# A change to a kernel

A Trainium2 kernel in raw Bass. Each change is traced through the code before it is run; then its result is given, and at the end why.

## The inputs

From the reference program:

~~~python
D_MODEL = 2048
BATCH = 1
SEQ = 256
DEPTH = 1
ATT_HEADS = 16
ATT_KV_HEADS = 2
HEAD_DIM = 64
ATT_WIDTH = ATT_HEADS * HEAD_DIM
KV_WIDTH = ATT_KV_HEADS * HEAD_DIM
GROUP = ATT_HEADS // ATT_KV_HEADS
WINDOW = 128
BLOCK = 128
ROT_DIM = HEAD_DIM // 4
ROPE_THETA = 500000.0
HG_HEADS = 8
HG_EXPAND = 128
HG_HEAD_V = 128
HG_F_WIDTH = HG_HEADS * HG_EXPAND
HG_V_WIDTH = HG_HEADS * HG_HEAD_V
CHUNK = 64
N_LB = DEPTH + 1
FFN_HIDDEN = ((8 * D_MODEL // 3 + 255) // 256) * 256
N_MOD = 6
IN_COLS = ATT_WIDTH + 2 * KV_WIDTH + 2 * HG_F_WIDTH + 2 * HG_V_WIDTH + 2 * D_MODEL
EPS = 1e-6
MIX_WIDTH = D_MODEL
HEAD_DIM_2 = 128
ATTN_WIDTH = MIX_WIDTH // 2
ATTN_HEADS = ATTN_WIDTH // HEAD_DIM_2
POOL_WIDTH = MIX_WIDTH - ATTN_WIDTH
POOL_WINDOWS = (2, 4, 8, 16)
POOL_GROUPS = len(POOL_WINDOWS)
POOL_GROUP_WIDTH = POOL_WIDTH // POOL_GROUPS
IN_WIDTH = 3 * ATTN_WIDTH + POOL_WIDTH
MOBA_BLOCK = 256
MOBA_TOPK = 3
Q_CHUNK = 64
REL_BUCKETS = 32
REL_MAX_DIST = 1024
NEG = -1e30
def setup_inputs(seed=0):
    out = dict(first_inputs(seed))
    for name, value in second_inputs(seed + 1).items():
        if name != "x":
            out[name + "_2"] = value
    return out
def setup_inputs(seed=0):
    import zlib
    import numpy as np
    out = dict(_drawn_inputs(seed))
    spreads = {}
    factors = {'attn_sinks': 2.972,
     'hg_lower_bounds': 3.87,
     'hg_norm': 3.149,
     'attn_norm_g_2': 5.415,
     'q_norm_g_2': 8.0,
     'k_norm_g_2': 8.0,
     'ffn_norm_g_2': 4.986,
     'conv_b_2': 8.0}
    for name, (base, spread) in spreads.items():
        noise = np.random.default_rng([zlib.crc32(name.encode()), seed]).standard_normal(out[name].shape)
        drawn = base * np.exp(spread * noise) if base else spread * noise
        out[name] = __import__('jax').numpy.asarray(drawn.astype(out[name].dtype))
    for name, factor in factors.items():
        out[name] = (out[name] * factor).astype(out[name].dtype)
    return out
~~~

## The kernel

This version passes the check below. Parts that the changes do not touch are left out, as marked.

~~~python
import math
import numpy as np
import concourse.bass as bass
from concourse import mybir
from contextlib import ExitStack
F32 = mybir.dt.float32
R32 = mybir.dt.float32r
BF16 = mybir.dt.bfloat16
I32 = mybir.dt.int32
ALU = mybir.AluOpType
ACT = mybir.ActivationFunctionType
AX = mybir.AxisListType
ds = bass.ds
P = 128
S = 256
D = 2048
DT = D // P
HEADS1, KV1, HD1 = 16, 2, 64
ROT = HD1 // 4
THETA = 500000.0
HGH = 8
CH = 64
LEVELS = (32, 16, 8, 4, 2, 1)
HID = 5632
HIDT = HID // P
HEADS2 = 8
BUCKETS, MAX_DIST = 32, 1024
WINDOWS = (2, 4, 8, 16)
EPS = 1e-6
NEG = -1e30
TINY = 1e-19
KC = 4
CW = 256
RING = 4
# ... lines 35 to 40 stand in the diff
                  ("g_post_ffn", DT), ("sinks", HEADS1), ("lb0", HGH), ("lb1", HGH), ("hg_norm", 1),
                  ("attn_norm_g_2", DT), ("q_norm_g_2", 1), ("k_norm_g_2", 1), ("pool_scale_2", 8),
                  ("ffn_norm_g_2", DT), ("conv_w_2", 3 * 2 * HIDT), ("conv_b_2", 2 * HIDT)):
    PAR[_name] = (_n, _n + _w)
    _n += _w
NPAR = _n
CON = {}
_n = 0
for _name, _w in (("ident", P), ("flip", P), ("rope_swap", P), ("kv_pick", 2 * P),
                  ("inv_freq", 1), ("band_mask", 3 * P), ("chunk_scan", S)):
    CON[_name] = (_n, _n + _w)
    _n += _w
NCON = _n
HANKEL_W = 3 * P
def constants():
    con = np.zeros((P, NCON), np.float32)
    p = np.arange(P)
    def put(name, a):
        con[:, CON[name][0]:CON[name][1]] = a.reshape(P, -1)
    put("ident", np.eye(P))
    put("flip", np.eye(P)[::-1])
# ... lines 62 to 91 left out
    scan = np.ones((P, S))
# ... lines 93 to 103 left out
class Job:
    def __init__(self, name, iters, groups, ada=()):
        self.name, self.iters, self.groups, self.ada = name, iters, groups, list(ada)
        self.chunks = [g[2] // KC for g in groups]
        self.offs = [sum(self.chunks[:n]) for n in range(len(groups))]
        self.n = sum(self.chunks)
# ... lines 110 to 112 left out
        self.at = [p + sum(a < p for a in self.ada) for p in range(self.n)]
        assert iters == 1 or (self.per % RING == 0 and self.n % RING == 0 and len(groups) % 2 == 0)
    def ada_at(self, k):
        p = self.ada[k]
        return self.at[p] + 1 + (k - self.ada.index(p))
def two_block_kernel(nc, xT, params, cons, level_in, count_in, hot_in, rel_bias, pos, w_ada, w_in, w_attn, w_hgrn, w_out,
                     w_ffn_in, w_ffn_out, w_in2, pool_w, w_out2, w_up, w_down, out, stop_after=None):
    ctx = ExitStack()
    with ctx:
# ... lines 122 to 132 left out
        par = place("par", [P, NPAR])
        con = place("con", [P, NCON])
        ones = place("ones", [P, P])
# ... lines 136 to 140 left out
        mod = place("mod", [P, 6 * DT])
        coef = place("coef", [P, 4, DT])
# ... lines 143 to 149 left out
        X = place("X", [P, DT, 2 * S], R32)
        mx, mx1, negm, den, es = [place(n, [P, 2, 4]) for n in ("mx", "mx1", "negm", "den", "es")]
        lbc = place("lbc", [P, 6, HGH])
        REG = cursor[0]
        KB = 1024
        first_acc = place("first_acc", [P, 2, ADA_CB], at=REG)
        stage = [place(f"stage{n}", [P, ADA_CB], at=REG + ((8 + 4 * n) if n < 8 else (56 + 4 * n)) * KB)
                 for n in range(STAGES)]
# ... lines 158 to 215 left out
                                              ("negm2", [P, 2, 4], F32), ("den2", [P, 2, 4], F32))
        PW = S + 16
        dve_pads = seq(REG + 80 * KB, *[(n, [P, 2, PW], F32) for n in ("pa", "pb_", "pc")])
        pool_pads = seq(REG + 68 * KB, *[(n, [P, 2, PW], F32) for n in ("ga", "gb", "gc")])
        pwt = place("pwt", [P, 4, 2, S], at=REG + 60 * KB)
        pful = place("pful", [P, 8, S], at=REG + 68 * KB)
        hank_dram = nc.dram_tensor("hank_dram", (HEADS2, HANKEL_W), F32, kind="Internal")
        psg = ctx.enter_context(nc.psum_tensor("psg", [P, 4, 512], F32))
        pss = ctx.enter_context(nc.psum_tensor("pss", [P, 4, 512], F32))
        def sem(name):
            return ctx.enter_context(nc.semaphore(name))
        landed = [sem(f"landed{n}") for n in range(RING)]
        raw_used = sem("raw_used")
        hi_ready = sem("hi_ready")
        pe_chunk = sem("pe_chunk")
        half_ready = sem("half_ready")
        ps_free = sem("ps_free")
        par_in, con_in, x_in, misc_in = sem("par_in"), sem("con_in"), sem("x_in"), sem("misc_in")
        ones_set = sem("ones_set")
        x_back = sem("x_back")
# ... lines 236 to 242 stand in the diff
        gate_ready, full_ready, fhi_ready, opnd_ready = sem("gate_ready"), sem("full_ready"), sem("fhi_ready"), sem("opnd_ready")
        sq_ready, ss_ready, rs_ready, nrm_full, nrm_hi, nrm_out = [sem(n) for n in
            ("sq_ready", "ss_ready", "rs_ready", "nrm_full", "nrm_hi", "nrm_out")]
        y_ready = sem("y_ready")
        out_done = sem("out_done")
        S1 = {n: sem("a1_" + n) for n in ("trig", "tab", "swap", "kr", "dup", "dupo", "vt", "vo", "qswap", "qr",
                                          "s", "mx", "e", "es", "pn", "pt", "pto", "pv", "hi", "lo", "kv_now", "step")}
        SH = {n: sem("hg_" + n) for n in ("act", "prep", "ln", "cp", "d", "exp", "pr", "vt", "vo", "sa", "sb", "ma", "mb",
                                          "sc", "sco", "o", "oo", "sq", "ss", "rs", "full", "hi", "lo", "lbm", "lbe")}
        S2 = {n: sem("a2_" + n) for n in ("sq", "ss", "rs", "qk", "vt", "vo", "row", "rowo", "dr", "hk", "s", "mx", "e",
                                          "pn", "pt", "pto", "pv", "ao", "hi", "lo", "mix", "mixp", "step", "pw", "pwm", "pfu", "phi", "plo")}
        gate_half, level_ld = sem("gate_half"), sem("level_ld")
        local, hl, mul_done, add_done, cmid = [sem(n) for n in ("dve_local", "hg_local", "mul_done", "add_done", "cmid")]
        SC = {n: sem("cv_" + n) for n in ("zero", "aff", "acc")}
        def col(i, c0, step):
            return c0 + i * step
        def wide(W, k0, kt, c0, step=0):
            return (W.rearrange("(k p) n -> p k n", p=P), k0, kt, c0, step)
        GATE_A, GATE_H = NP1 * P, NP1 * P + D
        def spread(n):
# ... lines 263 to 285 left out
        ADA_FIRST = 4
        r, h, G, m = RING, 0, 0, ADA_FIRST
        for n, j in enumerate(jobs):
            j.r0, j.h0, j.G0, j.m0 = r, h, G, m
            j.next = jobs[n + 1] if n + 1 < len(jobs) else None
            j.prev = jobs[n - 1] if n else None
            r += j.iters * j.per
            h += j.iters * j.n
            G += j.iters * len(j.groups)
            m += j.iters if j.ada else 0
        J = {j.name: j for j in jobs}
        def landing(j, i, k):
            return j.r0 + i * j.per + k
        def slot_of(j, k):
            return (j.r0 + k) % RING
        def landed_at(j, i, k):
            return 16 * ((j.r0 + k) // RING + 1) + i * (16 * j.per // RING)
        def ahead(j, i, p, final):
            q = p + RING
            if q < j.n:
                return j, i, q
# ... lines 307 to 312 stand in the diff
            if q >= RING:
                return landing(j, i, j.at[q - RING])
            if not is_first(i):
                return landing(j, i - 1, j.at[j.n - RING + q])
            if j.prev is None:
                return q
            return landing(j.prev, j.prev.iters - 1, j.prev.at[j.prev.n - RING + q])
        def group_no(j, i, g):
            return j.G0 + i * len(j.groups) + g
        def bank_of(j, g):
            return 2 * ((j.G0 + g) % 2)
        def chunks_done(j, i, g):
            return j.h0 + i * j.n + j.offs[g] + j.chunks[g]
        def sums_done(j, i, g):
            return group_no(j, i, g) + 2
        def all_sums(j):
            return sums_done(j, j.iters - 1, len(j.groups) - 1)
        def w_src(j, i, q):
            g, c = j.where[q]
            W, k0, kt, c0, step = j.groups[g]
            return W[:, k0 + c * KC:k0 + (c + 1) * KC, ds(c0 + i * step, CW)]
# ... lines 334 to 356 left out
        if stop_after is not None:
            RUN = RUN[:RUN.index(stop_after) + 1] if stop_after in RUN else []
# ... lines 359 to 368 left out
        def pooled(eng, step, g, pads):
# ... lines 370 to 374 left out
            src, dst, width = a, b, 1
            for _ in range(g + 1):
                step(eng.tensor_tensor(dst[:, :, 2 * width - 1:], src[:, :, 2 * width - 1:],
                                       src[:, :, width - 1:PW - width], ALU.add))
                src, dst, width = dst, (c if dst is b else b), 2 * width
            cnt = inv_count[:, g * S:(g + 1) * S][:, None, :].broadcast_to((P, 2, S))
            step(eng.tensor_tensor(a[:, :, 16:], src[:, :, 16:], cnt, ALU.mult))
            return eng.tensor_tensor(p2, a[:, :, 16:], p2, ALU.subtract)
        block = ctx.enter_context(nc.Block())
        def P_(name, a=0, b=None):
            lo, hi = PAR[name]
            return par[:, lo + a:(hi if b is None else lo + b)]
        def C_(name, a=0, b=None):
            lo, hi = CON[name]
            return con[:, lo + a:(hi if b is None else lo + b)]
        @block.sync
        def _(sp):
            sp.dma_start(par[:, :], params).then_inc(par_in, 16)
            ada_v = w_ada.rearrange("(k p) n -> p k n", p=P)
            def first_weights(q):
# ... lines 395 to 402 stand in the diff
                if n == 9:
                    sp.dma_start(con[:, :], cons).then_inc(con_in, 16)
                if live and n in (2 * DT + 2, 2 * DT + 6):
                    first_weights(0 if n == 2 * DT + 2 else 1)
            for q in (2, 3) if live else ():
                first_weights(q)
            def load(j, i, k, src, flat_=False):
                s = slot_of(j, k)
                sp.wait_ge(raw_used, landing(j, i, k) - RING + 1)
                if not is_static(i):
                    sp.sem_inc(sp_parted, 1)
                dst = raw[:, s, :, :].rearrange("p k n -> p (k n)") if flat_ else raw[:, s, :, :]
                sp.dma_start(dst, src).then_inc(landed[s], 16)
            def job_turn(j, i, final):
                for p in range(j.n):
                    nxt = ahead(j, i, p, final)
                    if nxt:
                        load(j, i, j.at[p], w_src(*nxt))
                    for k, a in enumerate(j.ada):
                        if a == p:
                            load(j, i, j.ada_at(k), ada_v[:, k, ds((j.m0 + i) * ADA_CB, ADA_CB)], True)
            for j in live:
                all_turns(sp, j, job_turn)
# ... lines 426 to 430 left out
        def _(pool):
            pool.dma_start(pos_i[:, :], bcast_rows(pos)).then_inc(misc_in, 16)
            def ada_pairs(acc, hl_, m, used):
                pool.wait_ge(raw_used, used)
                nc.gpsimd.tensor_tensor(acc[:, 0, :], acc[:, 0, :], acc[:, 1, :], ALU.add).then_inc(ada_pair, 1)
                pool.wait_ge(ada_pair, m + 1 - ADA_FIRST)
                pool.sem_inc(pool_parted, 1)
# ... lines 438 to 445 left out
            pool.wait_ge(mod_ready, 2)
# ... lines 447 to 485 left out
        def _(act):
# ... lines 487 to 491 left out
            def apart():
                act.sem_inc(act_parted, 1)
# ... lines 494 to 544 left out
            def norm_operand(fullb):
                for q in range(4):
                    act.wait_ge(nrm_full, 4 * opn[0] + q + 1)
                    nc.scalar.activation(X[:, 4 * q:4 * q + 4, 0:S], fullb[:, 4 * q:4 * q + 4, :], ACT.Copy
                                         ).then_inc(nrm_hi, 1)
                opn[0] += 1
            act.wait_ge(ones_set, 1)
# ... lines 552 to 558 left out
            def first_operand(q):
                act.wait_ge(mod_ready, q // 2 + 1)
                for t in range(4 * q, 4 * q + 4):
                    ins = nc.scalar.activation(X[:, t, 0:S], x1[:, t, :], ACT.Identity, scale=coef[:, 0, t:t + 1],
                                               bias=mod[:, t:t + 1])
# ... lines 564 to 630 left out
            if runs("m1"):
                act.preload_act_table_set("natural_log_exp_and_others")
                act.wait_ge(S1["lo"], 5)
                act.sem_inc(SH["oo"], 1)
# ... lines 635 to 696 left out
            def conv_after(j, k0):
                def after(i, g):
# ... lines 699 to 701 left out
                    for a in range(2):
                        o = PAR["conv_w_2"][0] + 2 * 2 * HIDT + t0 + a
                        ob = PAR["conv_b_2"][0] + t0 + a
                        nc.scalar.activation(cacc[:, g, a, :], cu[:, g, a, 2:], ACT.Identity,
                                             scale=par[:, ds(2 * i + o, 1)], bias=par[:, ds(2 * i + ob, 1)]
# ... lines 707 to 730 left out
            if runs("in2"):
# ... lines 732 to 770 left out
                nc.scalar.activation(X[:, 0:8, 0:S], proj2[:, V2:V2 + 8, :], ACT.Copy).then_inc(S2["hi"], 1)
                act.wait_ge(S2["pwm"], 1)
                for t in range(8):
                    ins = nc.scalar.activation(pful[:, t, :], pss[:, t // 2, (t % 2) * S:(t % 2 + 1) * S], ACT.Copy,
                                               scale=P_("pool_scale_2", t, t + 1))
                ins.then_inc(S2["pfu"], 1)
                act.wait_ge(S2["pfu"], 1)
                nc.scalar.activation(X[:, 8:16, 0:S], pful[:, :, :], ACT.Copy).then_inc(S2["phi"], 1)
# ... lines 779 to 789 left out
        def _(dve):
# ... lines 791 to 796 left out
            def here(ins):
                ins.then_inc(local, 1)
                ln[0] += 1
                dve.wait_ge(local, ln[0])
# ... lines 801 to 805 left out
            def take_sum(j, i, g, dst):
                b = bank_of(j, g)
                dve.wait_ge(half_ready, group_no(j, i, g) + 1)
                nc.vector.tensor_tensor(dst, psg[:, b:b + 2, 0:CW], half[:, b // 2, :, :], ALU.add).then_inc(ps_free, 1)
            def ada_step(acc, s, landed_n, used_n, k):
                w = raw[:, s, :, :].rearrange("p k n -> p (k n)")
                ck = P_("c", k, k + 1)
# ... lines 813 to 817 left out
                else:
                    nc.vector.scalar_tensor_tensor(acc[:, k % 2, :], w, ck, acc[:, k % 2, :], ALU.mult, ALU.add
                                                   ).then_inc(raw_used, 1)
            def ada_result(m):
                dve.wait_ge(ada_mm, m + 1)
                nc.vector.tensor_tensor(mod[:, ds(m * 8, 8)], pss[:, 3, 496:512:2],
                                        par[:, ds(m * 8 + PAR["b_ada"][0], 8)], ALU.add).then_inc(ada_out, 1)
            def job(j, dest, after=None, side=None, acc=None):
                def turn(j, i, final):
                    for p in range(j.n):
# ... lines 828 to 835 left out
                        for k, a in enumerate(j.ada):
                            if a == p:
                                n = j.ada_at(k)
                                if k == 0:
                                    dve.wait_ge(ada_mm, j.m0 + i)
# ... lines 841 to 855 left out
            def norm_operand(src, fullb, A, B):
                k = nrm[0]
                dve.wait_ge(rs_ready, rsn[0])
                for q in range(4):
                    t = slice(4 * q, 4 * q + 4)
                    here(nc.vector.tensor_tensor(fullb[:, t, :], src[:, t, :], mid(rstd[:, :], 4), ALU.mult))
                    for a in range(4):
                        n = 4 * q + a
                        ins = nc.vector.tensor_scalar(fullb[:, n, :], fullb[:, n, :], A[:, n:n + 1],
                                                      B[:, n:n + 1] if B is not None else None,
                                                      ALU.mult, ALU.add if B is not None else ALU.bypass)
                    ins.then_inc(nrm_full, 1)
                    dve.wait_ge(nrm_hi, 4 * k + q + 1)
                    nc.vector.tensor_tensor(X[:, t, S:2 * S], fullb[:, t, :], X[:, t, 0:S].bitcast(F32), ALU.subtract
                                            ).then_inc(nrm_out, 1)
                nrm[0] += 1
            rsn = [0]
            def mid(ap, n):
                return ap[:, None, :].broadcast_to((P, n, ap.shape[-1]))
            def last(ap, n):
                return ap[..., None].broadcast_to(tuple(ap.shape) + (n,))
            nc.vector.memset(eps_col[:, 0:1], EPS).then_inc(ps_free, 1)
            nc.vector.memset(eps_col[:, 1:2], TINY).then_inc(SH["mb"], 1)
            nc.vector.memset(ones[:, :], 1.0).then_inc(ones_set, 1)
            dve.wait_ge(ones_set, 1)
            nc.vector.tensor_copy(ones_r[:, :], ones[:, 0:2]).then_inc(ones_set, 1)
            dve.wait_ge(par_in, 16)
            def first_block(n, between={}):
# ... lines 884 to 893 stand in the diff
                        ins = nc.vector.tensor_scalar(acc, stage[s][:, :], ck, None, ALU.mult)
                    else:
                        ins = nc.vector.scalar_tensor_tensor(acc, stage[s][:, :], ck, acc, ALU.mult, ALU.add)
                    ins.then_inc(stage_used, 1)
                    if k in between:
                        between[k]()
# ... lines 900 to 906 stand in the diff
                dve.wait_ge(ada_out, n + 1)
                t0 = 8 * (n // 2)
                here(nc.vector.scalar_tensor_tensor(coef[:, 0, t0:t0 + 8], mod[:, DT + t0:DT + t0 + 8], 1.0,
                                                    P_("g_pre_mix", t0, t0 + 8), ALU.add, ALU.mult))
            def first_shift(n):
                first_result(n)
                dve.wait_ge(ada_out, n + 1)
                dve.sem_inc(mod_ready, 1)
            def first_full(q):
                for t in range(4 * q, 4 * q + 4):
                    ins = nc.vector.tensor_scalar(sq1[:, t, :], x1[:, t, :], coef[:, 0, t:t + 1], mod[:, t:t + 1],
                                                  ALU.mult, ALU.add)
                here(ins)
            def first_low(q):
                t = slice(4 * q, 4 * q + 4)
                dve.wait_ge(nrm_hi, q + 1)
                nc.vector.tensor_tensor(X[:, t, S:2 * S], sq1[:, t, :], X[:, t, 0:S].bitcast(F32), ALU.subtract
                                        ).then_inc(nrm_out, 1)
            first_block(0)
            dve.wait_ge(con_in, 16)
            nc.vector.tensor_copy(ident_bf[:, :], C_("ident")).then_inc(S1["lo"], 1)
            nc.vector.tensor_copy(band_bf[:, :], C_("band_mask")).then_inc(ones_set, 1)
            here(nc.vector.tensor_tensor(lbc[:, 0, :], P_("lb0"), P_("lb1"), ALU.max))
            here(nc.vector.tensor_tensor(lbc[:, 1, :], P_("lb0"), lbc[:, 0, :], ALU.subtract))
            nc.vector.tensor_tensor(lbc[:, 2, :], P_("lb1"), lbc[:, 0, :], ALU.subtract).then_inc(SH["lbm"], 1)
            dve.wait_ge(misc_in, 16)
            here(nc.vector.tensor_copy(ang[:, :], pos_i[:, :]))
            here(nc.vector.tensor_scalar(ang[:, :], ang[:, :], C_("inv_freq"), None, ALU.mult))
            here(nc.vector.tensor_scalar(turn_[:, :], ang[:, :], 1.0 / (2 * math.pi), 12582912.0, ALU.mult, ALU.add))
            here(nc.vector.tensor_scalar(turn_[:, :], turn_[:, :], 12582912.0, None, ALU.subtract))
            c1 = 6.28125
            c2 = float(np.float32(np.round((2 * math.pi - c1) * 2 ** 20) / 2 ** 20))
            c3 = 2 * math.pi - c1 - c2
            for cc in (c1, c2, c3):
                here(nc.vector.scalar_tensor_tensor(ang[:, :], turn_[:, :], -cc, ang[:, :], ALU.mult, ALU.add))
            here(nc.vector.tensor_scalar(red[:, :], ang[:, :], 3.1415925, -3.1415925, ALU.min, ALU.max))
            nc.vector.scalar_tensor_tensor(turn_[:, :], red[:, :], -1.0, red[:, :], ALU.mult, ALU.min).then_inc(S1["trig"], 1)
            dve.wait_ge(S1["trig"], 1)
            nc.vector.tensor_scalar(turn_[:, :], turn_[:, :], math.pi / 2, None, ALU.add).then_inc(S1["trig"], 1)
            M = lambda k: mod[:, k * DT:(k + 1) * DT]
            def unit_x():
                dve.wait_ge(rs_ready, 1)
                for q in range(4):
                    t = slice(4 * q, 4 * q + 4)
                    here(nc.vector.tensor_tensor(x1[:, t, :], x1[:, t, :], mid(rstd[:, :], 4), ALU.mult))
            def bounds():
                dve.wait_ge(SH["lbe"], 1)
                here(nc.vector.tensor_tensor(lbc[:, 3, :], lbc[:, 1, :], lbc[:, 2, :], ALU.add))
                here(nc.vector.reciprocal(lbc[:, 3, :], lbc[:, 3, :]))
                here(nc.vector.tensor_tensor(lbc[:, 4, :], lbc[:, 1, :], lbc[:, 3, :], ALU.mult))
                here(nc.vector.tensor_scalar(lbc[:, 5, :], lbc[:, 4, :], -1.0, 1.0, ALU.mult, ALU.add))
# ... lines 958 to 967 stand in the diff
            first_shift(3)
            first_full(2)
            first_low(2)
            if live:
                split_first(3)
            first_full(3)
            first_low(3)
            rsn[0] += 1
            nrm[0] += 1
            if runs("kv"):
                job(J["kv"], lambda i, g: proj[:, KA:KA + 2, :])
                def side(i, p, final):
                    if final and p == 1:
                        here(nc.vector.tensor_tensor(kr[:, :], proj[:, KA, :], cosk[:, :], ALU.mult))
                        dve.wait_ge(S1["swap"], 1)
                        here(nc.vector.tensor_tensor(ang[:, :], pss[:, 0, 0:S], sink_[:, :], ALU.mult))
                        nc.vector.tensor_tensor(kr[:, :], kr[:, :], ang[:, :], ALU.add).then_inc(S1["kr"], 1)
                job(J["qa"], lambda i, g: proj[:, ds(4 * i + 2 * g, 2), :], None, side)
            if runs("hg"):
                SN = 7
                sn = [0]
                def side(b, p, final):
# ... lines 990 to 995 left out
                    sk = par[:, ds(4 * b + PAR["sinks"][0], 4)]
                    if p == 1:
# ... lines 998 to 1002 left out
                        nc.vector.tensor_tensor(qr[:, :, :], q_cos[:, :, :], q_sin[:, :, :], ALU.add).then_inc(S1["qr"], 1)
                    if p == 5:
                        dve.wait_ge(S1["s"], b + 1)
                        nc.vector.tensor_reduce(mx[:, 0, :], pss[:, :, 0:P], AX.X, ALU.max)
                        step(nc.vector.tensor_reduce(mx[:, 1, :], pss[:, :, P:3 * P], AX.X, ALU.max))
                        step(nc.vector.tensor_tensor(mx1[:, :, :], mx[:, :, :], mid(sk, 2), ALU.max))
                        step(nc.vector.tensor_scalar(negm[:, :, :], mx1[:, :, :], -1.0, None, ALU.mult))
                        nc.vector.tensor_tensor(es[:, :, :], negm[:, :, :], mid(sk, 2), ALU.add).then_inc(S1["mx"], 1)
                    if p == 8:
                        dve.wait_ge(S1["es"], b + 1)
                        step(nc.vector.tensor_tensor(den[:, :, :], den[:, :, :], es[:, :, :], ALU.add))
# ... lines 1014 to 1022 left out
                def after(i, g):
                    if g == 1:
                        dve.wait_ge(SH["act"], 3 * i + 2)
                        for a in range(2):
                            t = proj[:, ds(2 * i + FH + a, 1), :]
                            ins = nc.vector.tensor_scalar(t, t, lbc[:, 5, ds(2 * i + a, 1)], lbc[:, 4, ds(2 * i + a, 1)],
                                                          ALU.mult, ALU.add)
                        ins.then_inc(SH["prep"], 1)
                job(J["hg"], lambda i, g: proj[:, ds((QH, FH, IH, GH)[g] + 2 * i, 2), :], after, side, ada_acc2)
            if runs("m1"):
# ... lines 1033 to 1037 left out
                def side(i, p, final):
# ... lines 1039 to 1045 left out
                    if q == 0:
                        f = proj[:, ds(FH + h, 1), :].rearrange("p a s -> p (a s)")
                        dve.wait_ge(SH["o"], h + 1)
                        nc.vector.tensor_scalar(hg_k[:, :], f, -1.0, 1.0, ALU.mult, ALU.add)
                        dve.wait_ge(SH["ln"], h + 1)
                        step(nc.vector.tensor_tensor_scan(cum, C_("chunk_scan"), hg_l[:, :], 0.0, ALU.mult, ALU.add))
# ... lines 1052 to 1073 left out
                    if q == 4:
                        for a, (s_, m_) in enumerate((("sa", "ma"), ("sb", "mb"))):
# ... lines 1076 to 1079 left out
                            nc.vector.tensor_reduce(s_ab[:, a, :], masked[:, :, :].rearrange("p l s -> p s l"), AX.X, ALU.add
# ... lines 1081 to 1084 left out
                def after(i, g):
                    n = 2 * i + g // 2
                    d = proj[:, ds(2 * n, 2), :]
                    if g % 2 == 0:
                        dve.wait_ge(gate_ready, n + 1)
                        nc.vector.tensor_scalar(d, d, 0.5, 0.5, ALU.mult, ALU.add).then_inc(gate_half, 1)
# ... lines 1091 to 1096 left out
                here(nc.vector.scalar_tensor_tensor(flat(hfull), flat3(proj[:, IH:IH + 8, :]), P_("hg_norm"), flat(hrs),
# ... lines 1098 to 1102 left out
            if runs("m2"):
                dve.wait_ge(mul_done, 8)
                def after(i, g):
# ... lines 1106 to 1112 left out
                    nc.vector.tensor_tensor(full[:, :, :], u_h[:, :, :], proj[:, ds(2 * n, 2), :], ALU.add).then_inc(full_ready, 1)
# ... lines 1114 to 1117 left out
            def residual(dst, coefs, k, first):
                rsn[0] += 1
                dve.wait_ge(rs_ready, rsn[0])
                for q in range(4):
                    t = slice(4 * q, 4 * q + 4)
                    here(nc.vector.tensor_tensor(y[:, t, :], y[:, t, :], mid(rstd[:, :], 4), ALU.mult))
                    for a in range(4):
                        n = 4 * q + a
                        ins = nc.vector.scalar_tensor_tensor(x_res[:, n, :], y[:, n, :], coefs[:, n:n + 1], x_res[:, n, :],
                                                             ALU.mult, ALU.add)
# ... lines 1128 to 1131 left out
            if runs("out"):
                job(J["out"], to_y(8, 4), acc=ada_acc3)
                dve.wait_ge(ada_out, J["out"].m0 + 2)
                here(nc.vector.scalar_tensor_tensor(coef[:, 1, :], M(4), 1.0, P_("g_pre_ffn"), ALU.add, ALU.mult))
                here(nc.vector.tensor_tensor(coef[:, 2, :], M(2), P_("g_post_mix"), ALU.mult))
                dve.wait_ge(x_back, 16)
                residual(x_res, coef[:, 2, :], 1, True)
                rsn[0] += 1
                norm_operand(x_res, sq, coef[:, 1, :], M(3))
# ... lines 1141 to 1150 left out
            def add_y(j, dst):
                def after(i, g):
                    dve.wait_ge(ps_free, sums_done(j, i, g))
                    d = dst[:, ds(2 * (len(j.groups) * i + g), 2), :]
                    nc.vector.tensor_tensor(d, d, t_g[:, :, :], ALU.add).then_inc(add_done, 1)
# ... lines 1156 to 1158 left out
            if runs("up1a"):
                job(J["up1a"], lambda i, g: (t_g, t_u)[g][:, :, :], swiglu(J["up1a"], 8, 16))
                job(J["dn1a"], to_y(8, 4), acc=ada_acc4)
                dve.wait_ge(ada_out, J["dn1a"].m0 + 2)
                here(nc.vector.tensor_tensor(coef[:, 3, :], M(5), P_("g_post_ffn"), ALU.mult))
                job(J["up1b"], lambda i, g: (t_g, t_u)[g][:, :, :], swiglu(J["up1b"], 20, 28))
                job(J["dn1b"], lambda i, g: t_g[:, :, :], add_y(J["dn1b"], y))
                residual(x_res, coef[:, 3, :], 2, False)
                rsn[0] += 1
                norm_operand(x_res, sq, P_("attn_norm_g_2"), None)
            if runs("in2"):
                job(J["in2"], lambda i, g: proj2[:, ds(4 * i + 2 * g, 2), :])
                def side(i, p, final):
                    if p == 1 and i == 0:
# ... lines 1173 to 1175 left out
                        here(nc.vector.tensor_scalar(den2[:, 0, 0:1], P_("q_norm_g_2"), P ** -0.5, None, ALU.mult))
                    if p == 5:
# ... lines 1178 to 1180 left out
                        gain = P_("k_norm_g_2") if i else den2[:, 0, 0:1]
# ... lines 1182 to 1185 left out
                def side(b, p, final):
                    if p == 3:
                        dve.wait_ge(S2["s"], b + 1)
                        nc.vector.tensor_reduce(mx2[:, 0, :], pss[:, :, 0:P], AX.X, ALU.max)
                        here(nc.vector.tensor_reduce(mx2[:, 1, :], pss[:, :, P:3 * P], AX.X, ALU.max))
                        nc.vector.tensor_scalar(negm2[:, :, :], mx2[:, :, :], -1.0, None, ALU.mult).then_inc(S2["mx"], 1)
                    if p == 6:
                        dve.wait_ge(S2["e"], 4 * b + 4)
                        here(nc.vector.reciprocal(den2[:, :, :], den2[:, :, :]))
# ... lines 1195 to 1200 left out
                for g in (2, 3):
                    ins = pooled(nc.vector, here, g, dve_pads)
                    if g == 2:
                        here(ins)
                ins.then_inc(S2["mix"], 1)
                dve.wait_ge(S2["hi"], 1)
                nc.vector.tensor_tensor(X[:, 0:8, S:2 * S], proj2[:, V2:V2 + 8, :], X[:, 0:8, 0:S].bitcast(F32), ALU.subtract
                                        ).then_inc(S2["lo"], 1)
                dve.wait_ge(S2["phi"], 1)
                nc.vector.tensor_tensor(X[:, 8:16, S:2 * S], pful[:, :, :], X[:, 8:16, 0:S].bitcast(F32), ALU.subtract
                                        ).then_inc(S2["plo"], 1)
            if runs("out2"):
                job(J["out2"], lambda i, g: t_g[:, :, :], add_y(J["out2"], x_res))
                rsn[0] += 1
                norm_operand(x_res, sq, P_("ffn_norm_g_2"), None)
            def conv(j, k0, f0, g0):
                def after(i, g):
                    t0 = (24 if j.name == "up2b" else 0) + (HIDT if g else 0)
                    n = 4 * (k0 + i) + 2 * g
                    for tap_ in (1, 0):
                        for a in range(2):
                            if tap_ == 1:
                                dve.wait_ge(SC["aff"], n + a + 1)
                            o = PAR["conv_w_2"][0] + tap_ * 2 * HIDT + t0 + a
                            ins = nc.vector.scalar_tensor_tensor(cacc[:, g, a, :], cu[:, g, a, tap_:tap_ + CW],
                                                                 par[:, ds(2 * i + o, 1)], cacc[:, g, a, :],
                                                                 ALU.mult, ALU.add)
# ... lines 1228 to 1239 left out
            if runs("up2a"):
                here(nc.vector.memset(cu[:, :, :, 0:2], 0.0))
                job(J["up2a"], lambda i, g: cu[:, g, :, 2:], conv(J["up2a"], 0, 30, 38))
                job(J["dn2a"], to_y(4, 2))
                here(nc.vector.memset(cu[:, :, :, 0:2], 0.0))
                job(J["up2b"], lambda i, g: cu[:, g, :, 2:], conv(J["up2b"], 12, 42, 50))
                job(J["dn2b"], lambda i, g: t_g[:, :, :], add_y(J["dn2b"], y))
                for q in range(4):
                    t = slice(4 * q, 4 * q + 4)
                    nc.vector.tensor_tensor(x_res[:, t, :], x_res[:, t, :], y[:, t, :], ALU.add).then_inc(y_ready, 1)
        @block.tensor
        def _(pe):
            def mm(out_, l, r_, start=True, stop=True):
                return nc.tensor.matmul(out_, l, r_, start=start, stop=stop)
            def ada_sum(acc, m):
                for t in range(8):
                    for a in range(2):
                        ins = mm(pss[:, 3, 496 + 2 * t:498 + 2 * t], acc[:, a, t * P:(t + 1) * P], ones_r[:, :],
                                 a == 0, a == 1)
                ins.then_inc(ada_mm, 1)
            def job(j, xs, ready=None, side=None, acc=None):
                def turn(i):
                    for p in range(j.n):
# ... lines 1263 to 1269 left out
                        for k in range(KC):
                            kk = c * KC + k
                            for t in range(2):
# ... lines 1273 to 1275 left out
                                if kk < kt - 1:
                                    mm(o, hi, x[:, kk, :], kk == 0, False)
                                    ins = mm(o[:, 0:S], lo, x[:, kk, 0:S], False, False)
                                else:
                                    mm(o[:, 0:S], lo, x[:, kk, 0:S], False, False)
                                    ins = mm(o, hi, x[:, kk, :], False, True)
# ... lines 1282 to 1286 left out
                def ada_block(m):
                    pe.wait_ge(ada_split, m + 1 - ADA_FIRST)
                    pe.wait_ge(ada_out, m)
# ... lines 1290 to 1295 left out
                def side(i, p):
                    if i == 1 and p == j.n // 2:
                        norm_sum(sqb, (0, 1))
                    if i == 1 and p == j.n - 2:
                        norm_sum(sqb, (2,))
                return side
            def norm_sum(sqb, qs=range(4)):
                pe.wait_ge(ones_set, 1)
                for q in qs:
                    pe.wait_ge(sq_ready, 4 * nrm[0] + q + 1)
                    for a in range(4):
                        t = 4 * q + a
                        ins = mm(pss[:, 0, 0:S], ones[:, :], sqb[:, t, :], t == 0, t == DT - 1)
                if qs[-1] == 3:
                    ins.then_inc(ss_ready, 1)
                    nrm[0] += 1
            nop = [0]
            def x_ready():
                k = nop[0]
                nop[0] += 1
                def ready(g, c):
# ... lines 1317 to 1333 stand in the diff
            if runs("kv"):
                pe.wait_ge(con_in, 16)
# ... lines 1336 to 1342 stand in the diff
                        return
                    if p == 0:
                        mm(pss[:, 0, 0:S], C_("rope_swap"), proj[:, KA, :]).then_inc(S1["swap"], 1)
                        for a in range(2):
                            ins = nc.tensor.transpose(pss[:, 2, a * P:(a + 1) * P], proj[:, VA, a * P:(a + 1) * P], C_("ident"))
                        ins.then_inc(S1["vt"], 1)
                    if p == 2:
                        pe.wait_ge(S1["kr"], 1)
                        for g in range(2):
                            mm(pss[:, 1, g * S:(g + 1) * S], C_("kv_pick", g * P, (g + 1) * P), kr[:, :]).then_inc(S1["dup"], 1)
                job(J["qa"], lambda g: X, None, side)
            if runs("hg"):
                pe.wait_ge(S1["dupo"], 1)
                pe.wait_ge(S1["vo"], 1)
                def side(b, p):
                    if p == 0:
                        mm(pss[:, 1, :], C_("rope_swap"), proj[:, ds(2 * b, 2), :].rearrange("p a s -> p (a s)")
                           ).then_inc(S1["qswap"], 1)
                    if p == 4:
                        pe.wait_ge(ada_out, b + J["hg"].m0)
                        pe.wait_ge(S1["lo"], b + 1)
                        pe.wait_ge(S1["qr"], b + 1)
                        pe.wait_ge(S1["kv_now"], b + 1)
                        for hh in range(4):
                            rows = slice(HD1 * (hh % 2), HD1 * (hh % 2) + HD1)
                            for a, (lo_, hi_) in enumerate(((0, P), (P, 3 * P))):
                                o = pss[:, hh, lo_:hi_]
                                mm(o, ident_bf[:, :], band_bf[:, lo_:hi_], True, False)
                                ins = mm(o, qr[rows, hh // 2, a * P:(a + 1) * P], kd_now[rows, 0:hi_ - lo_], False, True)
# ... lines 1372 to 1379 left out
                    if p == 13:
                        pe.wait_ge(S1["pto"], b + 1)
                        for hh in range(4):
# ... lines 1383 to 1385 left out
                            mm(o[:, 0:P], v0, probs_t[:, hh, 0:P])
                            mm(o[:, P:S], v0, probs_t[:, hh, P:2 * P], True, False)
                            ins = mm(o[:, P:S], v1, probs_t[:, hh, 2 * P:3 * P], False, True)
                        ins.then_inc(S1["pv"], 1)
                job(J["hg"], lambda g: X, None, side, ada_hl2)
            if runs("m1"):
                pe.wait_ge(S1["lo"], 5)
                pe.wait_ge(ada_out, J["hg"].m0 + 4)
                def side(i, p):
# ... lines 1395 to 1401 left out
                    if q == 3:
                        pe.wait_ge(SH["vo"], h + 1)
                        pe.wait_ge(SH["pr"], h + 1)
                        for a, s_ in enumerate(("sa", "sb")):
                            c = slice(a * P, (a + 1) * P)
                            for n in range(8):
                                l, r_ = (Rk[:, n, c], Pq[:, n, c]) if n < 7 else (hg_k[:, c], hg_q[:, c])
                                ins = mm(pss[:, 2 * a + n // 4, (n % 4) * P:(n % 4 + 1) * P], l, r_)
                            ins.then_inc(SH[s_], 1)
                    if q == 5:
                        pe.wait_ge(SH["ma"], h + 1)
                        mm(pss[:, 0, 0:P], r_c[:, :], p_c[:, :]).then_inc(SH["sc"], 1)
                        pe.wait_ge(SH["sco"], h + 1)
                        pe.wait_ge(SH["mb"], h + 2)
                        mm(pss[:, 2, 0:P], v_rows[:, 0, :], s_ab[:, 0, :])
                        mm(pss[:, 2, P:S], v_rows[:, 0, :], s_c[:, :], True, False)
                        mm(pss[:, 2, P:S], v_rows[:, 1, :], s_ab[:, 1, :], False, True).then_inc(SH["o"], 1)
                job(J["m1"], lambda g: attn_x if g % 2 else X, None, side)
                pe.wait_ge(SH["oo"], HGH + 1)
                pe.wait_ge(SH["sq"], 1)
                for n in range(4):
                    ins = mm(pss[:, n, :], ones[:, :], hsq[:, 2 * n:2 * n + 2, :].rearrange("p a s -> p (a s)"))
                ins.then_inc(SH["ss"], 1)
            if runs("m2"):
# ... lines 1426 to 1428 left out
                job(J["m2"], lambda g: hgrn_x if g % 2 else X, ready)
# ... lines 1430 to 1434 left out
            if runs("out"):
                pe.wait_ge(SH["rs"], 1)
                job(J["out"], lambda g: merged, operand_ready(0), early_sum(J["out"], sq_mix), ada_hl3)
                pe.wait_ge(ada_out, J["out"].m0 + 2)
# ... lines 1439 to 1441 left out
            if runs("up1a"):
                job(J["up1a"], lambda g: X, x_ready())
                job(J["dn1a"], lambda g: hid, operand_ready(8), None, ada_hl4)
                job(J["up1b"], lambda g: X)
# ... lines 1446 to 1449 left out
            if runs("in2"):
                job(J["in2"], lambda g: X, x_ready())
                def side(i, p):
                    if p == 0 and i == 0:
                        pe.wait_ge(misc_in, 48)
                        mm(pss[0:HEADS2, 0, 0:S], relb[0:BUCKETS, :], hot[0:BUCKETS, :]).then_inc(S2["row"], 1)
                    if p == 2:
# ... lines 1457 to 1461 left out
                        for n in range(4):
                            t = 8 * i + 2 * n
                            ins = mm(pss[:, n, :], ones[:, :], sq2[:, t:t + 2, :].rearrange("p a s -> p (a s)"))
                        ins.then_inc(S2["ss"], 1)
                job(J["in2v"], lambda g: X, None, side)
                def weighted_values(b):
                    pe.wait_ge(S2["pto"], b + 1)
                    for hh in range(4):
# ... lines 1470 to 1472 left out
                        mm(o[:, 0:P], v0, probs2_t[:, hh, 0:P])
                        mm(o[:, P:S], v0, probs2_t[:, hh, P:2 * P], True, False)
                        ins = mm(o[:, P:S], v1, probs2_t[:, hh, 2 * P:3 * P], False, True)
                    ins.then_inc(S2["pv"], 1)
                def side(b, p):
# ... lines 1478 to 1488 left out
                    if p == 2:
# ... lines 1490 to 1495 left out
                        for hh in range(4):
                            h = 4 * b + hh
                            for a, (lo_, hi_) in enumerate(((0, P), (P, 3 * P))):
                                o = pss[:, hh, lo_:hi_]
                                mm(o, C_("flip"), hank[:, h, P * (1 - a):S], True, False)
                                ins = mm(o, proj2[:, Q2 + h, a * P:(a + 1) * P], proj2[:, K2 + h, 0:hi_ - lo_], False, True)
# ... lines 1502 to 1509 left out
                job(J["in2p"], lambda g: X, None, side)
# ... lines 1511 to 1515 left out
                for g in range(4):
                    for n in range(2):
                        for k in range(2):
                            ins = mm(pss[:, g, n * S:(n + 1) * S], pwt[:, g, k, n * P:(n + 1) * P], proj2[:, P2 + 2 * g + k, :],
                                     k == 0, k == 1)
                ins.then_inc(S2["pwm"], 1)
            if runs("out2"):
# ... lines 1523 to 1527 left out
                job(J["out2"], lambda g: X, ready)
                norm_sum(sq)
            if runs("up2a"):
                job(J["up2a"], lambda g: X, x_ready())
                job(J["dn2a"], lambda g: hid, operand_ready(30))
                job(J["up2b"], lambda g: X)
                job(J["dn2b"], lambda g: hid, operand_ready(42))
def kernel(**inputs):
# ... lines 1536 to 1541 left out
    packed = {
        "c": cols(f["c"][0], DT), "b_ada": cols(f["b_ada"][0], 6 * DT), "g_pre_mix": cols(f["g_pre_mix"][0], DT),
# ... lines 1544 to 1552 left out
    arrays = {
        "xT": np.ascontiguousarray(f["x"][0].T), "params": np.concatenate([packed[n] for n in PAR], axis=1),
# ... lines 1555 to 1561 left out
    ins = {}
# ... lines 1563 to 1570 left out
~~~

## The check

Each version is built for the chip and then run in the instruction-level simulator with its race detector on. The run must end, and the outputs must be finite and agree with the reference within bounds. A version can fail by a data race, a semaphore race, a deadlock, NaN or inf, wrong values, a read of memory that it has not written, or a refusal by the build. The simulator fills memory that was never written with NaN and refuses most reads of bytes that still belong to an earlier tile.

## Change 1, to the kernel above

~~~diff
--- before.py
+++ after.py
@@ -35,6 +35,8 @@
 ADA_CB = 1024
 STAGES = 12
 FIRST_BLOCKS = (2, 0, 3, 1)
+FIRST_PE = tuple(n * 16 + k for n in range(4) for k in range(16) if k % 2 and (k < 15 or n == 3))
+FIRST_DVE = tuple(n for n in range(64) if n not in FIRST_PE)
 PAR = {}
 _n = 0
 for _name, _w in (("c", DT), ("b_ada", 6 * DT), ("g_pre_mix", DT), ("g_post_mix", DT), ("g_pre_ffn", DT),
@@ -236,7 +238,7 @@
         ada_pair, ada_half, ada_split = sem("ada_pair"), sem("ada_half"), sem("ada_split")
         ada_mm, ada_out = sem("ada_mm"), sem("ada_out")
         staged = [sem(f"staged{n}") for n in range(STAGES)]
-        stage_used, mod_ready = sem("stage_used"), sem("mod_ready")
+        stage_used, stage_summed, mod_ready = sem("stage_used"), sem("stage_summed"), sem("mod_ready")
         dve_chain = sem("dve_chain")
         act_chain = sem("act_chain")
         act_parted, sp_parted, pool_parted = sem("act_parted"), sem("sp_parted"), sem("pool_parted")
@@ -307,6 +309,8 @@
             if not final:
                 return j, i + 1, q - j.n
             return (j.next, 0, q - j.n) if j.next is not None else None
+        def first_terms(n):
+            return 1 + sum(at // DT == n for at in FIRST_PE)
         def half_slot(j, q):
             return (j.h0 + q) % RING
         def landing_of(j, i, q):
@@ -395,8 +399,11 @@
                 sp.dma_start(raw[:, q, :, :], w_src(jobs[0], 0, q)).then_inc(landed[q], 16)
             for n in range(ADA_FIRST * DT):
                 m, k, s = FIRST_BLOCKS[n // DT], n % DT, n % STAGES
-                if n >= STAGES:
-                    sp.wait_ge(stage_used, n - STAGES + 1)
+                before = n - STAGES
+                if before in FIRST_DVE:
+                    sp.wait_ge(stage_used, FIRST_DVE.index(before) + 1)
+                if before in FIRST_PE:
+                    sp.wait_ge(stage_summed, FIRST_PE.index(before) + 1)
                 sp.dma_start(stage[s][:, :], ada_v[:, k, m * ADA_CB:(m + 1) * ADA_CB]).then_inc(staged[s], 16)
                 if n == 5:
                     sp.dma_start(x1[:, :, :], xT.rearrange("(t p) s -> p t s", p=P)).then_inc(x_in, 16)
@@ -884,10 +891,12 @@
                 for k in range(DT):
                     at = n * DT + k
                     s = at % STAGES
+                    if at not in FIRST_DVE:
+                        continue
                     if k == 0 and n >= 2:
                         dve.wait_ge(ada_mm, n - 1)
                     if k >= 1:
-                        dve.wait_ge(stage_used, at)
+                        dve.wait_ge(stage_used, FIRST_DVE.index(at))
                     dve.wait_ge(staged[s], 16 * (at // STAGES + 1))
                     ck, acc = P_("c", k, k + 1), first_acc[:, n % 2, :]
                     if k == 0:
@@ -900,7 +909,9 @@
             def first_result(n):
                 m = FIRST_BLOCKS[n]
                 dve.wait_ge(ada_mm, n + 1)
-                nc.vector.tensor_tensor(mod[:, m * 8:m * 8 + 8], pss[:, 3, 496:512:2], P_("b_ada", m * 8, m * 8 + 8), ALU.add
+                terms = pss[:, 2 + n % 2, 0:16 * first_terms(n)].rearrange("p (j t z) -> p t j z", t=8, z=2)[:, :, :, 0]
+                here(nc.vector.tensor_reduce(coef[:, 2, 0:8], terms, AX.X, ALU.add))
+                nc.vector.tensor_tensor(mod[:, m * 8:m * 8 + 8], coef[:, 2, 0:8], P_("b_ada", m * 8, m * 8 + 8), ALU.add
                                         ).then_inc(ada_out, 1)
             def first_scale(n):
                 first_result(n)
@@ -958,10 +969,10 @@
                 dve.wait_ge(S1["tab"], 2)
                 here(nc.vector.tensor_scalar(cosq[:, :], cosk[:, :], HD1 ** -0.5, None, ALU.mult))
                 here(nc.vector.tensor_scalar(sinq[:, :], sink_[:, :], HD1 ** -0.5, None, ALU.mult))
-            first_block(1, {4: lambda: first_scale(0), 6: unit_x, 10: bounds})
+            first_block(1, {4: lambda: first_scale(0), 8: unit_x, 12: bounds})
             splits = (lambda: split_first(0), lambda: split_first(1)) if live else (lambda: None,) * 2
-            first_block(2, {4: lambda: first_shift(1), 6: lambda: first_full(0), 7: lambda: first_low(0),
-                            9: lambda: first_full(1), 10: lambda: first_low(1), 12: splits[0], 14: splits[1]})
+            first_block(2, {4: lambda: first_shift(1), 6: lambda: first_full(0), 8: lambda: first_low(0),
+                            10: lambda: first_full(1), 12: lambda: first_low(1), 14: splits[0], 15: splits[1]})
             first_block(3, {4: lambda: first_scale(2)})
             if live:
                 split_first(2)
@@ -1317,17 +1328,36 @@
                     if g == 0 and c < 4:
                         pe.wait_ge(nrm_out, 4 * k + c + 1)
                 return ready
+            def first_terms_of(n, ats):
+                for at in ats:
+                    pe.wait_ge(staged[at % STAGES], 16 * (at // STAGES + 1))
+                    j = FIRST_PE.index(at) - sum(b // DT < n for b in FIRST_PE)
+                    c2 = par[:, PAR["c"][0] + at % DT:PAR["c"][0] + at % DT + 2]
+                    for t in range(8):
+                        o = 16 * j + 2 * t
+                        ins = mm(pss[:, 2 + n % 2, o:o + 2], stage[at % STAGES][:, t * P:(t + 1) * P], c2)
+                    ins.then_inc(stage_summed, 1)
+            def first_sum(n):
+                pe.wait_ge(stage_used, sum(at < (n + 1) * DT for at in FIRST_DVE))
+                for t in range(8):
+                    o = 16 * (first_terms(n) - 1) + 2 * t
+                    ins = mm(pss[:, 2 + n % 2, o:o + 2], first_acc[:, n % 2, t * P:(t + 1) * P], ones[:, 0:2])
+                return ins
+            def first_own(n):
+                return [at for at in FIRST_PE if at // DT == n]
+            def first_ada(n):
+                if n >= 2:
+                    pe.wait_ge(ada_out, n - 1)
+                first_terms_of(n, first_own(n))
+                first_sum(n).then_inc(ada_mm, 1)
+            pe.wait_ge(par_in, 16)
+            pe.wait_ge(ones_set, 2)
+            first_ada(0)
             norm_sum(sq1)
-            def first_ada(n):
-                pe.wait_ge(stage_used, (n + 1) * DT)
-                if n:
-                    pe.wait_ge(ada_out, n)
-                for t in range(8):
-                    ins = mm(pss[:, 3, 496 + 2 * t:498 + 2 * t], first_acc[:, n % 2, t * P:(t + 1) * P], ones[:, 0:2])
-                ins.then_inc(ada_mm, 1)
-            pe.wait_ge(ones_set, 2)
-            for n in range(3):
+            for n in (1, 2):
                 first_ada(n)
+            pe.wait_ge(ada_out, 2)
+            first_terms_of(3, first_own(3)[:4])
             pe.sem_inc(S1["pv"], 1)
             pe.sem_inc(SH["sb"], 1)
             pe.sem_inc(SH["o"], 1)
@@ -1336,7 +1366,10 @@
                 pe.wait_ge(ones_set, 3)
                 def side(i, p):
                     if p == 1:
-                        first_ada(3)
+                        first_terms_of(3, first_own(3)[4:7])
+                        first_sum(3)
+                        first_terms_of(3, first_own(3)[7:])
+                        pe.sem_inc(ada_mm, 1)
                 job(J["kv"], lambda g: X, x_ready(), side)
                 def side(i, p):
                     if is_first(i):
~~~

### Trace

1. Hunks in order.
 - Constants `FIRST_PE` and `FIRST_DVE` split the 64 first-block indices.
 - New semaphore `stage_summed`.
 - `first_terms(n)` counts PSUM column groups.
 - The SP stage loop waits on `stage_used` or `stage_summed`, for `stage[s]`.
 - `first_block` on DVE skips the PE indices and re-indexes its `stage_used` waits.
 - `first_result` reduces `pss` bank 2+n%2 into `coef[:, 2, 0:8]`, then adds `b_ada`.
 - The `between` keys move.
 - On PE, `first_terms_of`, `first_sum` and a new `first_ada` write bank 2+n%2; `norm_sum(sq1)` moves behind block 0.
 - The kv `side` at p == 1 finishes block 3 and increments `ada_mm` with `pe.sem_inc`.

2. Index sets. Blocks 0 to 2 give PE k = 1,3,…,13 (7 each); block 3 gives 1,3,…,15 (8). The total is 29. DVE has 9, 9, 9 and 8, total 35. `first_terms` is 8, 8, 8, 9, so the widest use is 144 columns of a 512-column bank. Every `between` key (4, 8, 12; 4, 6, 8, 10, 12, 14, 15; 4) is even or is 15 of block 2, so DVE visits each one. No callback is lost.

3. Does the SP slot wait name the right reader? n=12: before=0, in DVE, wait `stage_used` 1. n=13: before=1, wait `stage_summed` 1. n=27: before=15, DVE index 8, wait 9. n=63: before=51, PE index 21+1=22, wait 23. Each semaphore is raised by one engine in index order, and `stage_summed` rises on the eighth matmul of a term. Matmuls complete in program order, so that increment covers the seven before it.

4. DVE chain. at=2 waits `stage_used` 1, at=15 waits 8, at=46 waits FIRST_DVE.index(46)=25. That equals the count of earlier DVE steps, so each accumulation sees its predecessor. k=0 of blocks 2 and 3 waits `ada_mm` 1 and 2, which frees `first_acc[0]` and `first_acc[1]` from the sums of blocks 0 and 1. `first_sum(n)` waits 9, 18, 27, 35, matching the totals.

5. Can it deadlock? PE block 0 needs stages up to 13 and `stage_used` 9. SP n=13 needs at=1, which PE does first. Then `norm_sum(sq1)` needs x, issued at n=5. DVE block 1 at k=4 waits `ada_mm` 1, already due from block 0; `unit_x` waits `rs_ready`, fed by that norm sum ahead of `first_ada(1)`. Block 2 at k=4 waits `ada_mm` 2, which needs stages up to 29 and `stage_used` 18, both earlier. Block 3: SP n=61 and n=63 need at=49 and 51, and PE issues 49, 51, 53, 55 before kv, waiting only `ada_out` 2 from `first_shift(1)`. The remaining 57, 59, 61, 63 can therefore land while kv chunk 0 runs. The weights for splits 0 and 1 leave SP at n=34 and 38, ahead of DVE at=46 and 47. No cycle appears; the body of `split_first` is left out and not judged.

6. Operands. `c2` at k=15 spans column 15 of `c` and column 0 of `b_ada`; both belong to `par`, landed under `pe.wait_ge(par_in, 16)`. Only z=0 is reduced, so the second column does no harm. The reduction view is 128 partitions × 8 × J fp32 from one PSUM input, legal for VectorE, and the add reads SBUF `coef` after `here`. `coef[:, 2, :]` gets its real value only after the `out` job, so the scratch use does not spoil it.

7. Does `start=True` on every term wipe earlier terms? By the Trainium skill's PSUM page, `first_mm` clears bits over the bank, not data. No term accumulates in PSUM; each owns its 16 columns. Values survive.

8. Bank reuse. Block 0 uses bank 2, block 1 bank 3. Block 2 returns to bank 2 after `pe.wait_ge(ada_out, n - 1)` = 1, so after the read of block 0. Block 3 returns to bank 3 behind `pe.wait_ge(ada_out, 2)`. The `norm_sum` output is bank 0. The `qa` transpose into bank 2 reads `proj`, which DVE fills after `first_scale(2)` in its stream.

9. Who tells DVE that each block is complete? Blocks 0 to 2: `first_sum(n).then_inc(ada_mm, 1)`, attached to the last matmul, which finishes last. Block 3 differs:
 `first_sum(3)` — its returned instruction gets no increment;
 `first_terms_of(3, first_own(3)[7:])` — at=63, j=7, columns 112 to 127 of bank 3, last matmul raises `stage_summed` to 29;
 `pe.sem_inc(ada_mm, 1)` — an instruction of its own.
 Does anything hold that increment until the matmuls complete? The waits in front are `staged[3]` for at=63, before the eight matmuls, and none after. Nobody waits for `stage_summed` 29: the last SP wait is 23 by step 3.

10. The Trainium skill's PSUM page says a sequencer-only instruction waits for prior instructions to be dispatched, not completed, so an increment behind a matmul is not a completion signal. So `ada_mm` can reach 4 while the eight matmuls of at=63, even the tail of `first_sum(3)`, still write bank 3.

11. The consumer: `first_shift(3)` calls `first_result(3)`: `dve.wait_ge(ada_mm, n + 1)` = 4, then `tensor_reduce` over `pss[:, 3, 0:144]`. Does another wait cover it? On DVE the printed waits before it are for block 3's own staging, `ada_mm` 3 and `split_first(2)`, which concerns weights. None follows a completion of at=63 on PE. By contrast `first_shift` itself waits `ada_out` before `dve.sem_inc(mod_ready, 1)`. Nothing closes this: PE writes and DVE reads of bank 3, same columns and quadrants, are unordered.

12. The same loose increment is also the only printed sign that PE has finished reading `stage[3]` and `first_acc[1]` before later users of the region; the layout is partly left out, so this stays secondary.

13. Forecast. Indices, slots, banks of blocks 0 to 2 and the wait order hold. The unordered pair of step 11 exists on every schedule, since no semaphore edge joins at=63's matmuls to the reduction. The expected first failure is a data race on PSUM bank 3; stale terms in `mod` would be its consequence. The remaining doubt is whether a bare `sem_inc` is modelled as following PE completion.

Verdict before the run: it fails with a data race (chance of passing: 17 in 100).

### Result

The version failed with a data race.

~~~text
PsumBankConflict: PSUM bank conflict (core 0): DVE READ(pss) and the earlier PE WRITE(pss) both use PSUM bank 7, partitions 0-31, and nothing orders them: the earlier instruction is PE instruction #312 and engine DVE is only synchronized with PE instructions through #224.
Prior Instruction I-8633 :  PE Matmult out=[dt.float32@pss_set+1662:[[2048, 128], [1, 2]]] in=[dt.float32@par_49_set+15:[[603, 128], [1, 2]], dt.float32@stage3_77_set+896:[[1024, 128], [1, 128]]] start_tensor_calc=True stop_tensor_calc=True tile_size=(128, 128) tile_position=(0, 0)  update:S[stage_summed]++1
Current Instruction I-5238 : DVE TensorReduce wait:S[ada_mm]>=4 out=[dt.float32@coef_58_set+32:[[64, 128], [1, 8]]] in=[dt.float32@pss_set+1536:[[2048, 128], [2, 8], [16, 9]]] op=AluOpType.add axis=AxisListType.X  update:S[dve_local]++1
~~~

## Trying a fix

Steps 9 to 11 found this: PE #312 is the last matmul of at=63, ending at column 127 of `pss[:, 3]` (bank 7). DVE's reduction waits `ada_mm` 4 from the bare `pe.sem_inc`, which orders PE only through #224. The repair attaches that increment to the last writing matmul.

~~~diff
--- before.py
+++ after.py
@@ -1367,8 +1367,6 @@
                 def side(i, p):
                     if p == 1:
-                        first_terms_of(3, first_own(3)[4:7])
-                        first_sum(3)
-                        first_terms_of(3, first_own(3)[7:])
-                        pe.sem_inc(ada_mm, 1)
+                        first_terms_of(3, first_own(3)[4:])
+                        first_sum(3).then_inc(ada_mm, 1)
                 job(J["kv"], lambda g: X, x_ready(), side)
                 def side(i, p):
~~~

All eight terms now precede `first_sum(3)`, whose last matmul raises `ada_mm` to 4 as in blocks 0 to 2; matmuls complete in order, so bank 3, `stage[3]` and `first_acc[1]` are covered. `stage_used` 35 does not depend on the moved at=63 term, whose slot needs only `stage_summed` 23, so no cycle appears. Columns and counts stay the same. The remaining risk is a fault hidden behind this one, in left-out users of the region. Chance of passing: 88 in 100.

The patched version passed the check.

The run confirms the cure in the simulator with the race detector on; the patched version was not run on a chip. Nothing of the change's split is undone. The patch gives up one overlap: `first_sum(3)` is now issued behind at=63 and its `staged` wait, instead of ahead of them. The forecast's concern about left-out users of the region met no failure in this run.

## Why change 1 failed

The rule comes from the Trainium skill's PSUM page: a sequencer instruction waits for earlier ones to be dispatched, not completed, so a completion signal must sit on the producing instruction itself, on a matmul behind it, or on a drain, unless the engine has drained behind the producer or has already waited for the producer's completion, as `first_shift` does for `ada_out`.

Before the change, `ins.then_inc(ada_mm, 1)` stood on the last matmul. By the same page a chip is exposed too: `PSUM_COLLISION`, or wrong terms in `mod`. Not run on one.

The trace in hindsight. Steps 9 to 11 decided it, and the message names just that pair.

Step 12 is false in "the only printed sign that PE has finished reading": at=63's last matmul also raises `stage_summed` to 29, as step 9 says, though nobody waits for it there. In the patched version `ada_mm` 4 sits on the last matmul of `first_sum(3)`, behind at=63's, so DVE's later instructions are ordered behind those reads; users on other engines are not shown.

The counts recomputed hold: 29 and 35 indices, waits 9, 18, 27, 35, columns 112 to 127 and 144. The result settles step 13's doubt: the checker does not treat a bare `sem_inc` as PE completion. The body of `split_first` stayed unseen.

Two lists in the trace are too short. Step 5's "waiting only `ada_out` 2" omits the `staged` wait that `first_terms_of` makes before each term; those stages reuse slots of block 2 terms that PE and DVE have passed by then, so no cycle follows. Step 11's list of DVE waits omits `ada_mm` 2, `ada_out` 3 and the `dve_local` waits of `here`; none of them follows at=63, so its conclusion stands.

To carry over. When matmuls are split into groups behind one ready signal, check that the increment sits on the last matmul of the last group or on a later matmul or drain, or that the consumer waits on that last matmul's own semaphore; a separate `pe.sem_inc` shows dispatch only for matmuls whose completion PE has not waited for or drained before it.
